# A change to a kernel

A Trainium2 kernel in raw Bass. Each change is traced through the code before it is run; then its result is given, and at the end why.

## The inputs

From the reference program:

~~~python
D_MODEL = 1024
BATCH = 1
SEQ = 512
DEPTH = 1
D_POOL = D_MODEL
POOL_GROUPS = 4
POOL_GROUP_DIM = D_POOL // POOL_GROUPS
POOL_WINDOWS = (2, 4, 8, 16)
D_MLSTM = D_MODEL
MLSTM_HEADS = 4
HEAD_DIM = D_MLSTM // MLSTM_HEADS
N_DIRS = 2
CONV_WIDTH = 5
CHUNK = 128
N_BRANCHES = 2
EPS = 1e-6
NEG_INIT = -1e30
SPLIT_SIZES = (D_POOL, D_POOL, D_MLSTM, D_MLSTM, D_MLSTM, D_MLSTM, D_MLSTM,
               2 * N_DIRS * MLSTM_HEADS, D_MODEL, D_MODEL)
D_IN = 2 * D_POOL + 5 * D_MLSTM + 2 * N_DIRS * MLSTM_HEADS + N_BRANCHES * D_MODEL
DEPTH_2 = 2
HEAD_DIM_2 = 64
A_Q_HEADS = 6
A_KV_HEADS = 2
WINDOW = 128
B_HEADS = 6
MOBA_BLOCK = 256
MOBA_TOPK = 3
MOBA_Q_CHUNK = 64
C_HEADS = 12
FOX_Q_BLOCK = 128
MEM_HEADS = 4
MEM_LEN = 256
EVEN_MIX = (A_Q_HEADS + B_HEADS + MEM_HEADS) * HEAD_DIM_2
ODD_MIX = (C_HEADS + MEM_HEADS) * HEAD_DIM_2
EVEN_IN = sum(EVEN_SPLIT)
ODD_IN = sum(ODD_SPLIT)
N_ALIBI = A_Q_HEADS + B_HEADS
NEG = -1e30
SCALE = HEAD_DIM_2 ** -0.5
def setup_inputs(seed=0):
    out = dict(first_inputs(seed))
    for name, value in second_inputs(seed + 1).items():
        if name != "x":
            out[name + "_2"] = value
    return out
def setup_inputs(seed=0):
    import zlib
    import numpy as np
    out = dict(_drawn_inputs(seed))
    spreads = {}
    factors = {'conv_qk_b': 8.0,
     'b_igate': 8.0,
     'e_norm_2': 8.0,
     'e_qk_norm_2': 8.0,
     'e_sinks_2': 5.937,
     'e_mem_norm_2': 8.0,
     'o_norm_2': 8.0,
     'o_qk_norm_2': 8.0,
     'o_mem_norm_2': 8.0}
    for name, (base, spread) in spreads.items():
        noise = np.random.default_rng([zlib.crc32(name.encode()), seed]).standard_normal(out[name].shape)
        drawn = base * np.exp(spread * noise) if base else spread * noise
        out[name] = __import__('jax').numpy.asarray(drawn.astype(out[name].dtype))
    for name, factor in factors.items():
        out[name] = (out[name] * factor).astype(out[name].dtype)
    return out
~~~

## The kernel

This version passes the check below. Parts that the changes do not touch are left out, as marked.

~~~python
from collections import namedtuple
from contextlib import ExitStack
import numpy as np
import concourse.bass as bass
from concourse import mybir
F32 = mybir.dt.float32
F32R = mybir.dt.float32r
ACT = mybir.ActivationFunctionType
ALU = mybir.AluOpType
AX = mybir.AxisListType
P = 128
D = 1024
KT = D // P
S = 512
TT = S // P
UC = 256
# ... lines 17 to 31 left out
MEM = 256
# ... lines 33 to 86 left out
def hybrid_block_then_two_attention_layers(nc, A, vecs_d, consts_d, out):
    stack = ExitStack()
    with stack:
        base = (nc.sbuf_base + 63) // 64 * 64
        K = 1024
        def at(name, shape, offset, dt=F32):
            return nc.alloc_sbuf_tensor_at(name, shape, dt, offset=base + offset)
        def sem(name):
            return stack.enter_context(nc.semaphore(name))
        HT, OP, RAW, WHI, WLO, R0, R1, R2, R3, R4, CST = (
            0, 32 * K, 64 * K, 80 * K, 96 * K, 112 * K, 128 * K, 144 * K, 160 * K, 177 * K, 193 * K)
        ht_hi = at("ht_hi", [P, KT, S], HT, F32R)
# ... lines 99 to 114 left out
        mkT = at("mkT", [P, 2, MEM], CST + 9 * K)
        mv = at("mv", [P, MT, MEM], CST + 11 * K)
        stats = at("stats", [P, 6, 64], CST + 13 * K)
# ... lines 118 to 120 left out
        xrow = at("xrow", [P, TT, D], R4)
        xnrow = at("xnrow", [P, TT, D], R0)
# ... lines 123 to 139 left out
        orow1 = at("orow1", [P, TT, D], R0)
        xagain = at("xagain", [P, TT, D], R1)
        gpost = at("gpost", [P, D], R2)
        junk = at("junk", [P, D], R2 + 4 * K)
# ... lines 144 to 162 left out
        acc = stack.enter_context(nc.psum_tensor("acc", [P, 4, S], F32))
# ... lines 164 to 176 left out
        acc_ready = sem("acc_ready")
        acc_free = sem("acc_evacuated")
# ... lines 179 to 185 left out
        xn_ready = sem("xn_ready")
        tr_ready = sem("tr_ready")
# ... lines 188 to 215 left out
        post_in = sem("post_in")
        post_ssq = sem("post_ssq")
# ... lines 218 to 246 left out
        plan = {}
        n_, a_ = 0, 0
        for name, units, accs in (("gates", 1, 1), ("u", 4, 4), ("za", 4, 4), ("mix", 1, 4), ("ga", 4, 4), ("pa", 4, 4),
                                  ("qk", 8, 8), ("v", 4, 4), ("ozb", 8, 8), ("gb", 4, 4), ("pb", 4, 4),
                                  ("wout", 4, 4), ("e_mem", 2, 2), ("e_qk", 6, 6), ("e_v", 2, 2),
                                  ("e_z", 4, 4), ("e_out", 4, 4), ("o_mem", 2, 2), ("o_f", 1, 1),
                                  ("o_qk", 7, 7), ("o_v", 3, 3), ("o_z", 4, 4), ("o_out", 4, 4)):
# ... lines 254 to 261 left out
        def pairs(eng, units, body, peel=0):
# ... lines 263 to 307 left out
        for L, q0 in enumerate((10, 12)):
# ... lines 309 to 318 left out
        def _(sp):
# ... lines 320 to 323 left out
            def load(view, col, n, slot):
                slot_free(n)
                for kh in range(2):
                    sp.dma_start(raw3[:, slot, 4 * kh:4 * kh + 4, :],
                                 view[:, 4 * kh:4 * kh + 4, bass.ds(col, UC)]).then_inc(w_loaded[slot], 16)
            def stage(name, view, col0, step=UC, peel=0):
                n0, _, units = plan[name]
                pairs(sp, units, lambda u, q: load(view, u * step + col0, u + n0, (n0 + q) % 2), peel)
            def halves(n, view, cols):
                slot_free(n)
                for half, col in enumerate(cols):
                    dst = raw3[:, n % 2, :, P * half:P * half + P]
# ... lines 336 to 339 left out
                    else:
                        sp.dma_start(dst, view[:, :, col:col + P]).then_inc(w_loaded[n % 2], 16)
            def narrow(n, view, col, width):
                slot_free(n)
                dst = raw[:, n % 2, 0:KT * width].rearrange("p (k c) -> p k c", k=KT)
# ... lines 345 to 348 left out
            for t in range(0, TT, 2):
                sp.dma_start(xrow[:, t, :], xv[:, t, :]).then_inc(x_in[t], 16)
# ... lines 351 to 363 left out
            with sp.Fori(0, HEADS) as h:
                load(W1, h * UC + COL_O, 2 * h + n, n % 2)
                load(W1, h * UC + COL_ZB, 2 * h + n + 1, (n + 1) % 2)
            stage("gb", W1, COL_GB)
            stage("pb", wview(A["w_proj_mlstm"][0]), 0)
            stage("wout", wview(A["w_out"][0]), 0)
# ... lines 370 to 384 left out
            for u in range(4):
                slot_free(n + u)
                cols = slice(UC * u, UC * u + UC)
                for e in range(2):
                    sp.dma_start(raw3[HD2 * e:HD2 * e + HD2, (n + u) % 2, 0:3, :],
                                 half_rows[e, :, :, cols]).then_inc(w_loaded[(n + u) % 2], 16)
                sp.dma_start(raw3[:, (n + u) % 2, 3:KT, :],
                             wview(A["e_w_out_2"][0])[:, 3:KT, cols]).then_inc(w_loaded[(n + u) % 2], 16)
# ... lines 393 to 396 left out
            for u in range(6):
                load(O_IN, CQ + UC * u, n + u, (n + u) % 2)
            load(O_IN, MQ, n + 6, (n + 6) % 2)
            n0 = plan["o_v"][0]
            for u in range(3):
                load(O_IN, CV + UC * u, n0 + u, (n0 + u) % 2)
# ... lines 403 to 410 left out
            for u, heads in enumerate(((0, 1, 2), (), (3, 4, 5, 6), (7, 8))):
# ... lines 412 to 414 left out
                load(O_IN, Z + UC * u, n, n % 2)
# ... lines 416 to 419 left out
            for u in range(4):
                sp.wait_ge(acc_free, plan["o_out"][1] + u + 1)
                sp.dma_start(outv[:, :, UC * u:UC * u + UC], xrow[:, :, UC * u:UC * u + UC]).then_inc(stored, 16)
            sp.wait_ge(stored, 64)
        @block.gpsimd
        def _(pool):
            step = Steps(pool, pool_step)
            def split(n, slot, loads, a_before):
                pool.wait_ge(w_loaded[slot], loads)
                if a_before is not None:
                    pool.wait_ge(acc_ready, a_before * 2 + 2)
                pool.sem_inc(units_begun, 1)
                nc.gpsimd.tensor_scalar(whi[:, slot, :], raw[:, slot, :], 1.0, 1.0, ALU.mult, ALU.mult).then_inc(w_hi, 1)
# ... lines 433 to 435 left out
            def split_narrow(n, a_before, width, groups):
                slot = n % 2
                pool.wait_ge(w_loaded[slot], loaded(n))
                if a_before is not None:
                    pool.wait_ge(acc_ready, 2 * (a_before + 1))
                nc.gpsimd.memset(whi[:, slot, 0:KT * P].bitcast(F32), 0.0)
                step(nc.gpsimd.memset(wlo[:, slot, 0:KT * P].bitcast(F32), 0.0))
# ... lines 443 to 487 left out
        def _(act):
            step = Steps(act, act_step)
            xv = A["x"][0].rearrange("(t p) d -> p t d", p=P)
            for t in range(1, TT, 2):
                act.dma_start(xrow[:, t, :], xv[:, t, :]).then_inc(x_in[t], 16)
# ... lines 493 to 496 left out
            seen = {"rssq": 0, "rvar": 0, "tr": 0, "hi": 0, "hn": 0, "exp": 0}
            def squares(src, dst, tiles, col, wait):
                for t in range(tiles):
                    wait(t)
                    nc.scalar.activation(dst[:, t, :], src[:, t, :], ACT.Square,
                                         accum_out=small[:, col + t:col + t + 1]).then_inc(rssq_ready, 1)
# ... lines 503 to 509 left out
            def heads_of_transposes(gain, dst, cols, bank=tr_bank):
                for k in range(KT):
                    seen["tr"] += 1
                    act.wait_ge(tr_ready, seen["tr"])
                    nc.scalar.activation(dst[:, k, :], bank(k)[:, 0:cols], ACT.Copy,
                                         scale=V(gain, k)).then_inc(tr_hi, 1)
            def head(src, dst):
                seen["hi"] += 1
                act.wait_ge(t_ready, seen["hi"])
                nc.scalar.activation(dst, src, ACT.Copy).then_inc(hi_ready, 1)
            def evac(a, s, half, dst, func, **kw):
                act.wait_ge(acc_ready, a * 2 + 1 + half)
                ins = nc.scalar.activation(dst, acc[:, 2 * s + half:2 * s + half + 1, :], func, **kw)
                if half:
                    ins.then_inc(acc_free, 1)
            def stage(name, dst, func, bias=None, peel=0):
                _, a0, units = plan[name]
                act.wait_ge(acc_free, a0)
                def body(u, q):
                    for half in range(2):
                        kw = {} if bias is None else {"bias": Vd(*bias, u * 2 + half)} if len(bias) == 1 else \
                            {"bias": Vd(bias[0], u * 2 + half + bias[1])}
                        evac(u + a0, (a0 + q) % 2, half, dst[:, bass.ds(u * 2 + half, 1), :], func, **kw)
# ... lines 533 to 535 left out
            squares(xrow, xnrow, TT, 0, lambda t: act.wait_ge(x_in[t], 16))
            act.wait_ge(vecs_in, 16)
            heads_of_transposes("pre_g", ht_hi, S, first_bank)
            def softplus_of_minus_abs(src, tmp):
                step(nc.scalar.activation(tmp, src, ACT.Abs))
                step(nc.scalar.activation(tmp, tmp, ACT.Exp, scale=-1.0))
# ... lines 542 to 544 left out
            _, a0, units = plan["u"]
            act.wait_ge(acc_free, a0)
            for u in range(units):
                for half in range(2):
                    evac(a0 + u, (a0 + u) % 2, half, uT[:, 2 * u + half:2 * u + half + 1, PAD:PAD + S], ACT.Copy)
# ... lines 550 to 563 left out
            _, a0, units = plan["qk"]
            def qk_body(u, q, first=False):
                for half in range(2):
# ... lines 567 to 569 left out
                    evac(u + a0, (a0 + q) % 2, half, cpad[:, slot:slot + 1, 2:2 + S], ACT.Copy)
            def qk_silu(u, q):
                for half in range(2):
                    slot = 2 * q + half
                    act.wait_ge(conv_ready, u * 2 + half + 1)
                    nc.scalar.activation(qkT[:, bass.ds(u * 2 + half, 1), :], cacc[:, slot:slot + 1, :], ACT.Silu,
# ... lines 576 to 587 left out
            _, a0, units = plan["v"]
            def v_body(u, q):
                s = (a0 + q) % 2
                for half in range(2):
                    act.wait_ge(acc_ready, u * 2 + 2 * a0 + 1 + half)
                    ins = nc.scalar.activation(vrow[:, 2 * half:2 * half + 2, bass.ds(u * VW, HD)],
                                               acc[:, 2 * s + half, :].rearrange("p (t c) -> p t c", t=2), ACT.Copy)
# ... lines 595 to 606 left out
            _, a0, _ = plan["ozb"]
            decays()
            for h in range(HEADS):
# ... lines 610 to 613 left out
                for t in range(TT):
# ... lines 615 to 620 left out
                    nc.scalar.activation(hfwd[:, t % 2, :], aux[:, b, 0:HD], ACT.Copy,
                                         scale=small[:, 16 + 2 * (t % 2):17 + 2 * (t % 2)]).then_inc(hf_ready, 1)
                    act.wait_ge(hb_ready, i + 1)
                    nc.scalar.activation(hsq[:], hrow[:, t, :], ACT.Square,
                                         accum_out=small[:, t:t + 1]).then_inc(hssq_ready, 1)
                act.wait_ge(hssq_ready, TT * (h + 1))
                step(nc.scalar.activation(small[:, 4:8], small[:, 0:4], ACT.Ln, scale=1.0 / HD, bias=V("eps")))
                nc.scalar.activation(small[:, 8:12], small[:, 4:8], ACT.Exp, scale=-0.5).then_inc(hrs_ready, 1)
                if h + 1 < HEADS:
                    decays()
                a += 1
                for half in range(2):
                    act.wait_ge(acc_ready, 2 * a + 1 + half)
                    bank = acc[:, 2 * (a % 2) + half, :]
                    nc.scalar.activation(bank, bank, ACT.Silu).then_inc(zb_ready, 1)
            for j in range(KT):
                head(ogT[:, j, :], op_hi[:, j, :])
            memv = A["mem_2"][0].rearrange("(t p) d -> p t d", p=P)
            act.dma_start(memrow[:], memv).then_inc(mem_in, 16)
            act.dma_start(masks2[:], consts_d[:, 2 * P + 2 * S:]).then_inc(masks2_in, 16)
            stage("gb", gbT, ACT.Sigmoid, ("b_merge", KT))
            squares(memrow, memn, MT, 20, lambda t: act.wait_ge(mem_in, 16))
            for j in range(KT):
                head(mergedT[:, j, :], ht_hi[:, j, :])
            act.dma_start(xagain[:], xv).then_inc(post_in, 16)
# ... lines 646 to 668 stand in the diff
                n = seen["hn"] + ahead + half
                act.wait_ge(acc_ready, 2 * a + 1 + half)
                if n >= 2:
                    act.wait_ge(sq_split, n - 1)
                nc.scalar.activation(hn_sq[:, n % 2, 0:cols], acc[:, 2 * (a % 2) + half, 0:cols], ACT.Square).then_inc(sq_ready, 1)
            def head_norm_rsqrt(cols):
                n0 = seen["hn"]
                for n in (n0, n0 + 1):
                    act.wait_ge(ssq_ready, n + 1)
                    if n >= 2:
                        act.wait_ge(hn_done, n - 1)
                    nc.scalar.activation(hn_rs[:, n % 2, 0:cols], aux[:, n % 2, 0:cols], ACT.Ln, scale=1.0 / HD2,
                                         bias=V("eps")).then_inc(ln_done, 1)
                for n in (n0, n0 + 1):
                    act.wait_ge(ln_done, n + 1)
                    nc.scalar.activation(hn_rs[:, n % 2, 0:cols], hn_rs[:, n % 2, 0:cols], ACT.Exp, scale=-0.5).then_inc(rs_ready, 1)
                seen["hn"] += 2
            def value_rows(a, dst, tiles, u):
                act.wait_ge(acc_free, a)
                for half in range(2):
                    act.wait_ge(acc_ready, 2 * a + 1 + half)
                    src = acc[:, 2 * (a % 2) + half, :]
                    if tiles == TT:
                        ins = nc.scalar.activation(dst[:, 2 * half:2 * half + 2, UC * u:UC * u + UC],
                                                   src.rearrange("p (t c) -> p t c", t=2), ACT.Copy)
                    else:
                        ins = nc.scalar.activation(dst[:, half, :], src[:, 0:UC], ACT.Copy)
                    if half:
                        ins.then_inc(acc_free, 1)
# ... lines 698 to 710 stand in the diff
                    softplus_of_minus_abs(frow[0:C_HEADS, 0, :], frow[0:C_HEADS, 1, :])
                _, a0, units = plan[name + "_qk"]
                for u in range(units):
                    for half in range(2):
                        head_norm_squares(a0 + u, half, S, 2 if u else 0)
                    if u:
                        head_norm_rsqrt(S)
                _, a0, units = plan[name + "_v"]
                for u in range(units):
                    value_rows(a0 + u, vv, TT, u)
                    if u == 0:
                        head_norm_rsqrt(S)
                az = plan[name + "_z"][1]
                jobs = JOBS[L]
                for i in range(len(jobs) + 7):
                    if L == 0 and i == 52:
                        act.dma_start(memrow[:], memv).then_inc(mem_in, 16)
                    if i < len(jobs):
                        job = jobs[i]
                        g = jobs_done + i
                        act.wait_ge(nm_ready, g + 1)
                        tile = pr[:, i % 4, 0:job.keys]
# ... lines 733 to 735 left out
                        nc.scalar.activation(tile, src, ACT.Exp, scale=-1.0, bias=stats[:, 1, i:i + 1],
                                             accum_out=stats[:, 2, i:i + 1]).then_inc(pr_ready, 1)
                        if job.sink is not None:
                            nc.scalar.activation(stats[:, 3, i:i + 1], V("sinks", job.sink), ACT.Exp,
                                                 scale=-1.0, bias=stats[:, 1, i:i + 1]).then_inc(es_ready, 1)
                    if 1 <= i <= len(jobs):
# ... lines 742 to 744 left out
                        nc.scalar.activation(tile, tile, ACT.Copy, scale=stats[:, 4, k:k + 1]).then_inc(norm_ready, 1)
                    if z_due(i) is not None:
                        hu = z_due(i)
                        act.wait_ge(acc_ready, 2 * az + hu + 1)
                        if hu >= 2:
                            act.wait_ge(lo_ready, 32 + 8 * L + hu - 1)
                        nc.scalar.activation(zT[:, hu % 2, :], acc[:, hu % 2, :], ACT.Tanh, scale=0.5).then_inc(th_ready, 1)
# ... lines 752 to 755 left out
                if L == 0:
                    squares(memrow, memn, MT, 20, lambda t: act.wait_ge(mem_in, 32))
                    heads_of_transposes("o_mem", memT[1][0], MEM)
        @block.vector
        def _(dve):
            step = Steps(dve, dve_step)
            seen = {"rssq": 0, "rsd": 0, "tr": 0, "t": 0, "lo": 0, "hn": 0, "arg": 0, "aT": 0}
            v = nc.vector
            def normalise(src, dst, tiles, col):
                for t in range(tiles):
                    c = small[:, col + t:col + t + 1]
                    seen["rssq"] += 1
                    dve.wait_ge(rssq_ready, seen["rssq"])
                    v.tensor_scalar(c, c, 1.0 / D, EPS, ALU.mult, ALU.add).then_inc(rvar_ready, 1)
                    if t:
                        scale_rows(src, dst, t - 1, col)
                scale_rows(src, dst, tiles - 1, col)
            def scale_rows(src, dst, t, col):
# ... lines 774 to 776 left out
                step(v.reciprocal(c, c))
                v.tensor_scalar(dst[:, t, :], src[:, t, :], c, None, ALU.mult).then_inc(xn_ready, 1)
            def rests_of_transposes(gain, hi, lo, cols, bank=tr_bank):
                for k in range(KT):
                    seen["tr"] += 1
                    dve.wait_ge(tr_hi, seen["tr"])
                    v.scalar_tensor_tensor(lo[:, k, :], bank(k)[:, 0:cols], V(gain, k),
                                           hi[:, k, :].bitcast(F32), ALU.mult, ALU.subtract).then_inc(tr_lo, 1)
# ... lines 785 to 793 left out
            step(v.memset(uT[:, :, PAD + S:UW], 0.0))
            normalise(xrow, xnrow, TT, 0)
            dve.wait_ge(vecs_in, 16)
            rests_of_transposes("pre_g", ht_hi, ht_lo, S, first_bank)
            G = lambda i, lo=0, hi=64: grow[lo:hi, i, :]
            dve.wait_ge(acc_ready, 2)
            v.tensor_scalar(G(0), acc[0:64, 0, :], vecs[0:64, VC["b_i"]:VC["b_i"] + 1], None, ALU.add)
            v.tensor_copy(G(1), acc[64:128, 0, :]).then_inc(acc_free, 1)
# ... lines 802 to 805 left out
            step(v.scalar_tensor_tensor(G(1), G(1), 0.0, G(2), ALU.min, ALU.subtract))
            step(v.tensor_tensor_scan(G(3), G(1), G(1), 0.0, ALU.add, ALU.bypass))
            v.tensor_copy(G(4, 0, 32), G(3, 0, 32))
            step(v.tensor_tensor(G(4, 32, 64), G(1, 32, 64), G(3, 32, 64), ALU.subtract))
            step(v.tensor_tensor(G(5), G(0), G(4), ALU.subtract))
            v.tensor_tensor_scan(rowmax[0:32, :], G(5, 0, 32), G(5, 0, 32), FLOOR, ALU.max, ALU.bypass)
            back = G(5, 32, 64)[:, ::-1]
            step(v.tensor_tensor_scan(rowmax[32:64, ::-1], back, back, FLOOR, ALU.max, ALU.bypass))
            v.tensor_tensor(G(5, 64, 128), G(4), rowmax[:], ALU.add).then_inc(gm_ready, 1)
            _, a0, units = plan["u"]
            for g, w in enumerate(WINDOWS):
                dve.wait_ge(acc_free, a0 + g + 1)
                for j in (2 * g, 2 * g + 1):
                    u = uT[:, j, :]
                    src, margin = u, 1
                    step(v.tensor_tensor(win_s[:, 0, 1:UW], u[:, 0:UW - 1], u[:, 1:UW], ALU.add))
                    cur, lo, hi, shift = 0, 1, UW, 1
                    while 2 * shift < w:
                        lo, hi = lo + shift, hi - shift
                        step(v.tensor_tensor(win_s[:, 1 - cur, lo:hi], win_s[:, cur, lo - shift:hi - shift],
# ... lines 826 to 830 left out
                    step(v.tensor_tensor(ends, ends, edge, ALU.mult))
                    if j >= 4:
                        dve.wait_ge(hi_ready, j - 3)
                    tile_written(v.scalar_tensor_tensor(win_t[:, j % 4, :], sums, 1.0 / w, u[:, PAD:PAD + S],
                                                        ALU.mult, ALU.subtract))
# ... lines 836 to 844 left out
            for name, j in (("e_qk", 0), ("e_qk", 2), ("e_qk", 4), ("o_qk", 0), ("o_qk", 2)):
                step(v.tensor_scalar(V(name, j), V(name, j), -HD2 ** -0.5, None, ALU.mult))
            step(v.tensor_scalar(V("sinks", 0, A_HEADS), V("sinks", 0, A_HEADS), -1.0, None, ALU.mult))
            _, a0, _ = plan["mix"]
            dve.wait_ge(acc_free, a0)
            for g in range(4):
                s = (a0 + g) % 2
                dve.wait_ge(acc_ready, 2 * (a0 + g + 1))
                for half in range(2):
                    j = 2 * g + half
                    dve.wait_ge(hi_ready, 8 + j - 3)
                    tile_written(v.scalar_tensor_tensor(win_t[:, j % 4, :], acc[:, 2 * s + half, :], V("pool_scale", j),
                                                        zaT[:, j, :], ALU.mult, ALU.mult))
                dve.wait_ge(t_ready, seen["t"])
                dve.sem_inc(acc_free, 1)
                for j in (2 * g, 2 * g + 1):
                    rest(win_t[:, j % 4, :], op_hi[:, j, :], op_lo[:, j, :])
            _, a0, units = plan["pa"]
            dve.wait_ge(acc_free, a0)
            def pa_body(u, q):
                for half in range(2):
                    dve.wait_ge(acc_ready, u * 2 + 2 * a0 + 1 + half)
                    m = mergedT[:, bass.ds(u * 2 + half, 1), :]
                    b = 2 * ((a0 + q) % 2) + half
                    ins = v.tensor_tensor(m, acc[:, b:b + 1, :], m, ALU.mult)
# ... lines 870 to 872 left out
            _, a0, units = plan["qk"]
            dve.wait_ge(acc_free, a0)
            v.memset(cpad[:, :, 0:2], 0.0)
            step(v.memset(cpad[:, :, 2 + S:CW], 0.0))
            def conv(u, q, first=False):
                dve.wait_ge(acc_free, u + a0 + 1)
                for half in range(2):
# ... lines 880 to 884 left out
                    step(v.tensor_scalar(out_, cpad[:, slot, 0:S], tap(0), None, ALU.mult))
                    for k in range(1, TAPS):
                        ins = v.scalar_tensor_tensor(out_, cpad[:, slot, k:k + S], tap(k), out_, ALU.mult, ALU.add)
                        if k < TAPS - 1:
                            step(ins)
# ... lines 890 to 896 left out
            step.loop(units // 2 - 1, 4 * (TAPS - 1), conv_pair)
            step(v.memset(vrow[:, :, :].rearrange("p t (h c) -> p t h c", h=HEADS)[:, :, :, HD:VW], 1.0))
# ... lines 899 to 909 left out
            def probabilities(h):
# ... lines 911 to 913 left out
                for j in range(TT):
# ... lines 915 to 917 left out
                    for d in range(2):
# ... lines 919 to 921 left out
                        ins = v.scalar_tensor_tensor(prob[:, d, j, lo:hi], aux[:, 2 + j % 2, lo:hi], HD ** -0.5,
                                                     decay[:, n % 4, 0:hi - lo], ALU.mult, ALU.mult)
# ... lines 924 to 926 left out
            _, a0, _ = plan["ozb"]
            for h in range(HEADS):
                for t in range(TT):
# ... lines 930 to 935 left out
                    step(v.tensor_tensor(small[:, c:c + 2], small[:, c:c + 2], floorc[:, t, :, h], ALU.max))
# ... lines 937 to 939 left out
                    v.scalar_tensor_tensor(hrow[:, t, :], aux[:, b + 1, 0:HD], small[:, c + 1:c + 2], hfwd[:, t % 2, :],
                                           ALU.mult, ALU.add).then_inc(hb_ready, 1)
                dve.wait_ge(hrs_ready, h + 1)
                for t in range(TT):
                    ins = v.tensor_scalar(hrow[:, t, :], hrow[:, t, :], small[:, 8 + t:9 + t], None, ALU.mult)
# ... lines 945 to 949 left out
                for half in range(2):
                    dve.wait_ge(zb_ready, 2 * h + half + 1)
                    og = ogT[:, 2 * h + half, :]
                    ins = v.tensor_tensor(og, acc[:, 2 * (a % 2) + half, :], og, ALU.mult)
                ins.then_inc(acc_free, 1)
                dve.wait_ge(acc_free, a + 1)
                for e in range(2):
                    j = 2 * h + e
                    dve.wait_ge(hT_ready, j + 1)
                    tile_written(v.scalar_tensor_tensor(ogT[:, j, :], aux[:, e, :], V("mlstm_g", j), ogT[:, j, :],
                                                        ALU.mult, ALU.mult))
            for j in range(KT):
                rest(ogT[:, j, :], op_hi[:, j, :], op_lo[:, j, :])
            normalise(memrow, memn, MT, 20)
            _, a0, units = plan["pb"]
            dve.wait_ge(acc_free, a0)
            for u in range(units):
                for half in range(2):
                    j = 2 * u + half
                    dve.wait_ge(acc_ready, 2 * (a0 + u) + 1 + half)
                    ins = v.tensor_tensor(gbT[:, j, :], acc[:, 2 * ((a0 + u) % 2) + half, :], gbT[:, j, :], ALU.mult)
                    if half:
                        ins.then_inc(acc_free, 1)
                        dve.wait_ge(acc_free, a0 + u + 1)
                    else:
                        step(ins)
                    tile_written(v.tensor_tensor(mergedT[:, j, :], mergedT[:, j, :], gbT[:, j, :], ALU.add))
                for j in (2 * u, 2 * u + 1):
                    rest(mergedT[:, j, :], ht_hi[:, j, :], ht_lo[:, j, :])
            rests_of_transposes("e_mem", *memT[0], MEM)
            dve.wait_ge(masks2_in, 16)
# ... lines 981 to 1014 stand in the diff
            def head_norm_scale(n, a, dst, gain):
                dve.wait_ge(acc_free, a + 1)
                dve.wait_ge(rs_ready, n + 1)
                v.scalar_tensor_tensor(dst, dst, gain, hn_rs[:, n % 2, 0:dst.shape[-1]],
                                       ALU.mult, ALU.mult).then_inc(hn_done, 1)
# ... lines 1020 to 1030 stand in the diff
                if L:
                    a = plan["o_f"][1]
                    step(v.memset(csum[:], 0.0))
                    dve.wait_ge(acc_ready, 2 * (a + 1))
                    dve.wait_ge(acc_free, a)
                    R = lambda i: frow[0:C_HEADS, i, :]
                    v.tensor_copy(R(0), acc[0:C_HEADS, 2 * (a % 2), :]).then_inc(acc_free, 1)
                    dve.wait_ge(acc_free, a + 1)
                    v.tensor_scalar(R(0), R(0), vecs[0:C_HEADS, VC["o_bf"]:VC["o_bf"] + 1], None, ALU.add).then_inc(gate_rows, 1)
                    dve.wait_ge(gate_rows, 2)
                    dve.wait_ge(gate_exp, 2)
                    step(v.scalar_tensor_tensor(R(1), R(0), 0.0, R(1), ALU.min, ALU.subtract))
                    step(v.tensor_tensor_scan(R(2), R(1), R(1), 0.0, ALU.add, ALU.bypass))
                    v.tensor_copy(csum[0:C_HEADS, :], R(2)).then_inc(csum_ready, 1)
                _, a0, units = plan[name + "_qk"]
                def scale_unit(u):
                    for half in range(2):
                        j = 2 * u + half
                        head_norm_scale(seen["hn"] - 2 + half, a0 + u, qk[:, j, :], V(name + "_qk", QK_GAINS[L][j]))
                for u in range(units):
                    for half in range(2):
                        head_norm_raw(a0 + u, half, qk[:, 2 * u + half, :])
                    if u:
                        scale_unit(u - 1)
                    seen["hn"] += 2
                scale_unit(units - 1)
                jobs = JOBS[L]
                az = plan[name + "_z"][1]
                DIST, WINDOW = masks2[:, 0:S], masks2[:, S + P:S + P + 2 * WIN]
                for i in range(len(jobs) + 8):
                    if i < len(jobs):
                        job, g = jobs[i], done + i
                        logits = logit_bank(i)[:, 0:job.keys]
                        least = stats[:, 1, i:i + 1]
                        if job.bias is not None:
# ... lines 1066 to 1070 left out
                            else:
                                full = DIST if kind == "dist" else WINDOW
                                tile = bias_h[:, job.slot, 0:full.shape[-1]]
                                if job.t == 0:
                                    step(v.tensor_scalar(tile, full, slope, None, ALU.mult))
                            width = tile.shape[-1]
# ... lines 1077 to 1079 left out
                            ins = v.tensor_tensor_reduce(out=pr[:, i % 4, 0:job.keys], in0=logits,
                                                         in1=tile[:, width - job.keys:width], scale=1.0, scalar=-FLOOR,
                                                         op0=ALU.add, op1=ALU.min, accum_out=least)
# ... lines 1083 to 1085 left out
                        if job.sink is not None:
                            step(ins)
                            ins = v.tensor_scalar(least, least, V("sinks", job.sink), None, ALU.min)
                        ins.then_inc(nm_ready, 1)
                    if 1 <= i <= len(jobs):
                        k = i - 1
                        dve.wait_ge(pr_ready, done + k + 1)
                        if jobs[k].sink is not None:
                            dve.wait_ge(es_ready, k + 1)
                            step(v.tensor_tensor(stats[:, 2, k:k + 1], stats[:, 2, k:k + 1], stats[:, 3, k:k + 1], ALU.add))
                        v.reciprocal(stats[:, 4, k:k + 1], stats[:, 2, k:k + 1]).then_inc(ri_ready, 1)
# ... lines 1097 to 1102 left out
                    if z_due(i) is not None:
                        hu = z_due(i)
                        dve.wait_ge(th_ready, 8 * L + hu + 1)
                        tile = zT[:, hu % 2, :]
                        ins = v.scalar_tensor_tensor(tile, tile, 1.0, acc[:, hu % 2, :], ALU.add, ALU.mult)
# ... lines 1108 to 1113 left out
                    if i >= 13 and (i - 13) % KT == 0 and i < len(jobs) + 7:
# ... lines 1115 to 1118 left out
                        else:
                            dve.wait_ge(z_half, 4 * L + j // 2 + 1)
                        tile_written(v.scalar_tensor_tensor(zT[:, j % 2, :], out_bank(j), 0.5, zT[:, j % 2, :],
                                                            ALU.mult, ALU.mult))
# ... lines 1123 to 1126 left out
                if L == 0:
                    normalise(memrow, memn, MT, 20)
                _, a0, units = plan[name + "_out"]
                def residual(u, q):
                    for half in range(2):
                        dve.wait_ge(acc_ready, u * 2 + 2 * a0 + 1 + half)
                        rows = xrow[:, 2 * half:2 * half + 2, bass.ds(u * UC, UC)]
                        bank = acc[:, 2 * ((a0 + q) % 2) + half, :].rearrange("p (t c) -> p t c", t=2)
                        ins = v.tensor_tensor(rows, bank, rows, ALU.add)
                        if half:
                            ins.then_inc(acc_free, 1)
                for u in range(units):
                    residual(u, u % 2)
                    if L == 0 and u == 0:
                        rests_of_transposes("o_mem", *memT[1], MEM)
        @block.tensor
        def _(pe):
            seen = {"xn": 0, "tr": 0, "hn": 0, "aT": 0}
# ... lines 1145 to 1153 left out
            def by_channels(n, a, s, b, x_hi, x_lo, cols=S):
                unit_waits(n, a)
                for half in range(2):
                    channel_half(s, b, half, x_hi, x_lo, cols)
            def channel_half(s, b, half, x_hi, x_lo, cols=S, tiles_split=None):
                for k in range(KT):
                    if tiles_split is not None and half == 0:
                        next_tile(tiles_split, k)
                    c = k * UC + half * P
                    ins = product(acc[:, 2 * b + half, 0:cols], whi[:, s, c:c + P], wlo[:, s, c:c + P],
                                  x_hi[:, k, :], x_lo[:, k, :], k == 0, k == KT - 1)
                ins.then_inc(acc_ready, 1)
            def by_rows(n, a, s, b, x_hi, x_lo, tiles=TT):
                unit_waits(n, a)
                per = tiles // 2
                for t in range(tiles):
                    out_ = acc[:, 2 * b + t // per, UC * (t % per):UC * (t % per) + UC]
                    for k in range(KT):
                        ins = product(out_, x_hi[:, k, P * t:P * t + P], x_lo[:, k, P * t:P * t + P],
                                      whi[:, s, k * UC:k * UC + UC], wlo[:, s, k * UC:k * UC + UC], k == 0, k == KT - 1)
                    if t % per == per - 1:
                        ins.then_inc(acc_ready, 1)
            def rows_as_tiles_come(n, a, s, b, x_hi, x_lo, rests_before, tiles=range(KT)):
                if tiles[0] == 0:
                    unit_waits(n, a)
                for k in tiles:
                    pe.wait_ge(lo_ready, rests_before + k + 1)
                    for t in range(TT):
                        ins = product(acc[:, 2 * b + t // 2, UC * (t % 2):UC * (t % 2) + UC],
                                      x_hi[:, k, P * t:P * t + P], x_lo[:, k, P * t:P * t + P],
                                      whi[:, s, k * UC:k * UC + UC], wlo[:, s, k * UC:k * UC + UC],
                                      k == 0 and t % 2 == 0, k == KT - 1 and t % 2 == 1)
                        if k == KT - 1 and t % 2:
                            ins.then_inc(acc_ready, 1)
# ... lines 1188 to 1200 left out
            def row_transpose(t, k):
                return nc.tensor.transpose(aux[:, k % 4, P * t:P * t + P], xnrow[:, t, P * k:P * k + P], ident[:])
            def next_tile(before, k):
                if 1 <= k and k + 3 < KT:
                    for t in range(TT):
                        ins = row_transpose(t, k + 3)
                    ins.then_inc(tr_ready, 1)
                pe.wait_ge(tr_lo, before + k + 1)
            def transposes(rows, tiles):
                seen["xn"] += tiles
                pe.wait_ge(xn_ready, seen["xn"])
                for k in range(KT):
                    if seen["tr"] >= 4:
                        pe.wait_ge(tr_lo, seen["tr"] - 3)
                    for t in range(tiles):
                        ins = nc.tensor.transpose(aux[:, k % 4, P * t:P * t + P], rows[:, t, P * k:P * k + P], ident[:])
                    ins.then_inc(tr_ready, 1)
                    seen["tr"] += 1
            pe.wait_ge(ident_in, 16)
            for t in range(TT):
                seen["xn"] += 1
                pe.wait_ge(xn_ready, seen["xn"])
                for k in range(KT):
                    ins = nc.tensor.transpose(first_bank(k)[:, P * t:P * t + P], xnrow[:, t, P * k:P * k + P], ident[:])
                    if t == TT - 1:
                        ins.then_inc(tr_ready, 1)
            seen["tr"] += KT
            pe.wait_ge(w_split, 1)
            for k in range(KT):
                pe.wait_ge(tr_lo, k + 1)
                ins = product(acc[:, 0, :], whi[:, 0, P * k:P * k + P], wlo[:, 0, P * k:P * k + P],
                              ht_hi[:, k, :], ht_lo[:, k, :], k == 0, k == KT - 1)
            ins.then_inc(acc_ready, 2)
            stage("u", by_channels, ht_hi, ht_lo, peel=1)
# ... lines 1235 to 1238 left out
            stage("za", by_channels, ht_hi, ht_lo)
            n, a0, _ = plan["mix"]
            pe.wait_ge(lo_ready, 8)
            for g in range(4):
                unit_waits(n, a0 + g)
                for m in range(2):
                    for kk in range(2):
                        c = (2 * g + kk) * UC + P * m
                        ins = product(acc[:, 2 * ((a0 + g) % 2) + m, :], whi[:, n % 2, c:c + P], wlo[:, n % 2, c:c + P],
                                      op_hi[:, 2 * g + kk, :], op_lo[:, 2 * g + kk, :], kk == 0, kk == 1)
                    ins.then_inc(acc_ready, 1)
            stage("ga", by_channels, ht_hi, ht_lo)
            pe.wait_ge(lo_ready, 16)
            stage("pa", by_channels, op_hi, op_lo)
            stage("qk", by_channels, ht_hi, ht_lo)
            stage("v", by_rows, ht_hi, ht_lo)
# ... lines 1255 to 1296 left out
            n0, a0, _ = plan["ozb"]
# ... lines 1298 to 1300 left out
            for h in range(HEADS):
                n, a = n0 + 2 * h, a0 + 2 * h
                unit_waits(n, a)
                channel_half(n % 2, a % 2, 0, ht_hi, ht_lo)
# ... lines 1305 to 1308 left out
                channel_half(n % 2, a % 2, 1, ht_hi, ht_lo)
# ... lines 1310 to 1312 left out
                channel_half(n % 2, a % 2, 0, ht_hi, ht_lo)
                if h + 1 < HEADS:
                    scores(h + 1)
                channel_half(n % 2, a % 2, 1, ht_hi, ht_lo)
                if h + 1 < HEADS:
                    score_tiles(h + 1, (2, 3))
            output_transposes(HEADS - 1)
            stage("gb", by_channels, ht_hi, ht_lo)
            pe.wait_ge(lo_ready, 24)
            stage("pb", by_channels, op_hi, op_lo)
            rows_stage("wout", ht_hi, ht_lo, 24, 0)
            def sum_squares(cols):
                n = seen["hn"]
                pe.wait_ge(sq_split, n + 1)
                if n >= 2:
                    pe.wait_ge(ln_done, n - 1)
                mm(aux[:, n % 2, 0:cols], bones_r[:], hn_hi[:, n % 2, 0:cols], start=True, stop=False)
                mm(aux[:, n % 2, 0:cols], bones_r[:], hn_lo[:, n % 2, 0:cols], start=False, stop=True).then_inc(ssq_ready, 1)
                seen["hn"] += 1
            done = 0
            for L, name in enumerate("eo"):
                qk, vv = LAYERS[L]
                pe.wait_ge(tr_lo, seen["tr"])
                if L == 0:
# ... lines 1337 to 1350 stand in the diff
                    n, a, _ = plan["o_f"]
                    unit_waits(n, a)
                    for k in range(KT):
                        next_tile(split_before, k)
                        ins = product(acc[:, 2 * (a % 2), :], whi[:, n % 2, P * k:P * k + P],
                                      wlo[:, n % 2, P * k:P * k + P], ht_hi[:, k, :], ht_lo[:, k, :], k == 0, k == KT - 1)
                    ins.then_inc(acc_ready, 2)
                n0, a0, units = plan[name + "_qk"]
                for u in range(units):
                    if L or u:
                        if u == 0:
                            sum_squares(MEM)
                            sum_squares(MEM)
                        by_channels(n0 + u, a0 + u, (n0 + u) % 2, (a0 + u) % 2, ht_hi, ht_lo)
                    else:
                        unit_waits(n0, a0)
                        for half in range(2):
                            channel_half(n0 % 2, a0 % 2, half, ht_hi, ht_lo, S, split_before)
                        sum_squares(MEM)
                        sum_squares(MEM)
                    if u:
                        sum_squares(S)
                        sum_squares(S)
                n0, a0, units = plan[name + "_v"]
                for u in range(units):
                    by_rows(n0 + u, a0 + u, (n0 + u) % 2, (a0 + u) % 2, ht_hi, ht_lo)
# ... lines 1377 to 1379 left out
                def z_product(i):
                    u, half, k = i // (2 * KT), i // KT % 2, i % KT
                    n0, a0, _ = plan[name + "_z"]
                    n, a = n0 + u, a0 + u
                    if k == 0 and half == 0:
                        pe.wait_ge(w_split, n + 1)
                        if u:
                            pe.wait_ge(z_half, 4 * L + u)
                    if k == 0 and half and u:
                        pe.wait_ge(acc_free, a)
                    c = k * UC + half * P
                    ins = product(acc[:, half, :], whi[:, n % 2, c:c + P], wlo[:, n % 2, c:c + P],
                                  ht_hi[:, k, :], ht_lo[:, k, :], k == 0, k == KT - 1)
                    if k == KT - 1:
                        ins.then_inc(acc_ready, 1)
                jobs = JOBS[L]
                n_out, a_out, _ = plan[name + "_out"]
                pe.wait_ge(acc_free, plan[name + "_z"][1])
                pe.wait_ge(hn_done, seen["hn"])
                for i in range(len(jobs) + 5):
                    if i < len(jobs):
# ... lines 1401 to 1404 left out
                        keysT = mkT if job.bias is None else qk
# ... lines 1406 to 1422 left out
                    if i == len(jobs) + 2:
                        pe.wait_ge(acc_free, a_out)
                        pe.wait_ge(pr_ready, done + len(jobs))
                        rows_as_tiles_come(n_out, a_out, n_out % 2, a_out % 2, op_hi, op_lo, 32 + 8 * L, range(0, 3))
                    if i >= 6 and i % 2 == 0:
# ... lines 1428 to 1431 left out
                        if job.t == 0 and (L or j >= 2):
                            pe.wait_ge(t_ready, 31 + 8 * L + j)
# ... lines 1434 to 1440 left out
                rows_stage(name + "_out", op_hi, op_lo, 32 + 8 * L, 1 if L == 0 else None, 3)
def columns(v):
    return np.ascontiguousarray(np.reshape(v, (-1, P)).T)
def pack(inputs):
    vecs = np.zeros((P, NVEC), np.float32)
    def put(name, block, rows=slice(None)):
        vecs[rows, VC[name]:VC[name] + block.shape[1]] = block
# ... lines 1448 to 1457 left out
    for half in range(2):
        put("e_qk", inputs["e_qk_norm_2"][0].T, slice(HD2 * half, HD2 * half + HD2))
        put("o_qk", inputs["o_qk_norm_2"][0].T, slice(HD2 * half, HD2 * half + HD2))
        put("b_i", inputs["b_igate"][0, half][:, None], slice(32 * half, 32 * half + HEADS))
        put("b_f", inputs["b_fgate"][0, half][:, None], slice(32 * half, 32 * half + HEADS))
    put("sinks", np.broadcast_to(inputs["e_sinks_2"][0][None, :], (P, A_HEADS)))
    put("o_bf", inputs["o_b_f_2"][0][:, None], slice(0, C_HEADS))
# ... lines 1465 to 1469 left out
def kernel(**inputs):
# ... lines 1471 to 1477 left out
    aps = {k: nc.dram_tensor(k + "_dram", a.shape, F32, kind="ExternalInput").ap() for k, a in arrays.items()}
# ... lines 1479 to 1482 left out
~~~

## The check

Each version is built for the chip and then run in the instruction-level simulator with its race detector on. The run must end, and the outputs must be finite and agree with the reference within bounds. A version can fail by a data race, a semaphore race, a deadlock, NaN or inf, wrong values, a read of memory that it has not written, or a refusal by the build. The simulator fills memory that was never written with NaN and refuses most reads of bytes that still belong to an earlier tile.

## Change 1, to the kernel above

~~~diff
--- before.py
+++ after.py
@@ -646,23 +646,14 @@
             act.dma_start(gpost[:], A["norm_post_g"][0:1, :].to_broadcast([P, D])).then_inc(post_in, 16)
             heads_of_transposes("e_mem", memT[0][0], MEM)
             _, a0, units = plan["wout"]
-            act.wait_ge(acc_free, a0)
-            def wout_body(u, q):
-                s = (a0 + q) % 2
-                for half in range(2):
-                    act.wait_ge(acc_ready, u * 2 + 2 * a0 + 1 + half)
-                    ins = nc.scalar.activation(orow1[:, 2 * half:2 * half + 2, bass.ds(u * UC, UC)],
-                                               acc[:, 2 * s + half, :].rearrange("p (t c) -> p t c", t=2), ACT.Copy)
-                    if half:
-                        ins.then_inc(acc_free, 1)
-                act.wait_ge(acc_free, u + a0 + 1)
+            for u in range(units):
                 for t in range(TT):
-                    nc.scalar.activation(junk[:, UC * t:UC * t + UC], orow1[:, t, bass.ds(u * UC, UC)], ACT.Square,
-                                         accum_out=stats[:, 5, bass.ds(u + units * t, 1)]).then_inc(post_ssq, 1)
-            for u in range(units):
-                if u:
-                    act.wait_ge(post_ssq, TT * u)
-                wout_body(u, u % 2)
+                    act.wait_ge(acc_ready, 2 * (a0 + u) + 1 + t // 2)
+                    bank = acc[:, 2 * ((a0 + u) % 2) + t // 2, :]
+                    c = UC * (t % 2)
+                    nc.scalar.activation(junk[:, UC * t:UC * t + UC], bank[:, c:c + UC], ACT.Square,
+                                         accum_out=stats[:, 5, units * t + u:units * t + u + 1]).then_inc(post_ssq, 1)
+                act.wait_ge(post_ssq, TT * (u + 1))
             act.wait_ge(post_var, 1)
             nc.scalar.activation(small[:, 0:4], small[:, 0:4], ACT.Sqrt).then_inc(post_sd, 1)
             def head_norm_squares(a, half, cols, ahead=0):
@@ -698,13 +689,17 @@
             jobs_done = 0
             for L, name in enumerate("eo"):
                 qk, vv = LAYERS[L]
+                _, a0, _ = plan[name + "_mem"]
+                if L == 0:
+                    for half in range(2):
+                        head_norm_squares(a0, half, MEM)
                 squares(xrow, xnrow, TT, 0,
                         lambda t: act.wait_ge(*((x_rows, t + 1) if L == 0 else (acc_free, plan["e_out"][1] + 4))))
-                _, a0, _ = plan[name + "_mem"]
-                for half in range(2):
-                    head_norm_squares(a0, half, MEM)
+                if L:
+                    for half in range(2):
+                        head_norm_squares(a0, half, MEM)
+                heads_of_transposes(name + "_norm", ht_hi, S)
                 value_rows(a0 + 1, mv, MT, 0)
-                heads_of_transposes(name + "_norm", ht_hi, S)
                 head_norm_rsqrt(MEM)
                 if L:
                     act.wait_ge(gate_rows, 2)
@@ -981,34 +976,39 @@
             v.tensor_copy(causal_r[:], masks2[:, S:S + P])
             v.tensor_copy(bones_r[:], bones[:])
             v.tensor_copy(ident_r[:], ident[:]).then_inc(masks_r, 1)
-            def post_gain(u):
+            _, a0, units = plan["wout"]
+            dve.wait_ge(post_in, 32)
+            dve.wait_ge(acc_free, a0)
+            for u in range(units):
+                cols = slice(UC * u, UC * u + UC)
                 for t in range(TT):
-                    cols = slice(UC * u, UC * u + UC)
-                    ins = v.tensor_tensor(orow1[:, t, cols], orow1[:, t, cols], gpost[:, cols], ALU.mult)
-                return ins
-            dve.wait_ge(post_in, 32)
-            for u in range(3):
+                    dve.wait_ge(acc_ready, 2 * (a0 + u) + 1 + t // 2)
+                    bank = acc[:, 2 * ((a0 + u) % 2) + t // 2, :]
+                    c = UC * (t % 2)
+                    ins = v.tensor_tensor(orow1[:, t, cols], bank[:, c:c + UC], gpost[:, cols], ALU.mult)
+                step(ins)
                 dve.wait_ge(post_ssq, TT * (u + 1))
-                post_gain(u)
-            dve.wait_ge(post_ssq, TT * 4)
+                dve.sem_inc(acc_free, 1)
             step(v.reduce_sum(small[:, 0:4], stats[:, 5, 0:16].rearrange("p (t u) -> p t u", t=TT), AX.X))
             v.tensor_scalar(small[:, 0:4], small[:, 0:4], 1.0 / D, EPS, ALU.mult, ALU.add).then_inc(post_var, 1)
-            step(post_gain(3))
             dve.wait_ge(post_sd, 1)
             step(v.reciprocal(small[:, 4:8], small[:, 0:4]))
             for t in range(TT):
                 v.scalar_tensor_tensor(xrow[:, t, :], orow1[:, t, :], small[:, 4 + t:5 + t], xagain[:, t, :],
                                        ALU.mult, ALU.add).then_inc(x_rows, 1)
-            def head_norm_raw(a, half, dst):
+            def head_norm_raw(a, half, dst, split_now=True):
                 n = seen["hn"] + half
                 dve.wait_ge(sq_ready, n + 1)
                 dve.wait_ge(acc_free, a)
                 ins = v.tensor_copy(dst, acc[:, 2 * (a % 2) + half, 0:dst.shape[-1]])
                 if half:
                     ins.then_inc(acc_free, 1)
+                if split_now:
+                    head_norm_split(half, dst.shape[-1])
+            def head_norm_split(half, cols):
+                n = seen["hn"] + half
                 if n >= 2:
                     dve.wait_ge(ssq_ready, n - 1)
-                cols = dst.shape[-1]
                 step(v.tensor_copy(hn_hi[:, n % 2, 0:cols], hn_sq[:, n % 2, 0:cols]))
                 v.tensor_tensor(hn_lo[:, n % 2, 0:cols], hn_sq[:, n % 2, 0:cols], hn_hi[:, n % 2, 0:cols].bitcast(F32),
                                 ALU.subtract).then_inc(sq_split, 1)
@@ -1020,11 +1020,19 @@
             done = 0
             for L, name in enumerate("eo"):
                 qk, _ = LAYERS[L]
-                normalise(xrow, xnrow, TT, 0)
                 a0 = plan[name + "_mem"][1]
-                for half in range(2):
-                    head_norm_raw(a0, half, mkT[:, half, :])
+                if L == 0:
+                    for half in range(2):
+                        head_norm_raw(a0, half, mkT[:, half, :], split_now=False)
+                    normalise(xrow, xnrow, TT, 0)
+                else:
+                    normalise(xrow, xnrow, TT, 0)
+                    for half in range(2):
+                        head_norm_raw(a0, half, mkT[:, half, :])
                 rests_of_transposes(name + "_norm", ht_hi, ht_lo, S)
+                if L == 0:
+                    for half in range(2):
+                        head_norm_split(half, MEM)
                 for half in range(2):
                     head_norm_scale(seen["hn"] + half, a0, mkT[:, half, :], V(name + "_qk", 5 if L == 0 else 3))
                 seen["hn"] += 2
@@ -1337,14 +1345,18 @@
                     pe.wait_ge(masks_r, 1)
                 n0, a0, _ = plan[name + "_mem"]
                 by_channels(n0, a0, n0 % 2, a0 % 2, *memT[L], MEM)
+                def first_transposes(rows):
+                    for t in rows:
+                        seen["xn"] += 1
+                        pe.wait_ge(xn_ready, seen["xn"])
+                        for k in range(4):
+                            ins = row_transpose(t, k)
+                            if t == TT - 1:
+                                ins.then_inc(tr_ready, 1)
+                early = range(0, 2 * L)
+                first_transposes(early)
                 by_rows(n0 + 1, a0 + 1, (n0 + 1) % 2, (a0 + 1) % 2, *memT[L], MT)
-                for t in range(TT):
-                    seen["xn"] += 1
-                    pe.wait_ge(xn_ready, seen["xn"])
-                    for k in range(4):
-                        ins = row_transpose(t, k)
-                        if t == TT - 1:
-                            ins.then_inc(tr_ready, 1)
+                first_transposes(range(len(early), TT))
                 split_before = seen["tr"]
                 seen["tr"] += KT
                 if L:
~~~

### Trace

1. The diff, in order.
 - ACT wout: the copy to `orow1` is gone. `Square` now reads the `acc` bank directly, writes `junk` and `stats[:, 5]`, and increments `post_ssq`. The `acc_free` wait and increment are gone.
 - ACT layer start: for L=0, `head_norm_squares` moves ahead of `squares`. `heads_of_transposes` moves ahead of `value_rows` in both layers.
 - DVE wout: `tensor_tensor` reads the `acc` bank and `gpost`, writes `orow1`, and DVE increments `acc_free`.
 - DVE `head_norm_raw` is divided. For L=0 the raw copy precedes `normalise` and the split follows `rests_of_transposes`.
 - PE: `first_transposes`. For L=1, rows 0 and 1 go before the memory-value `by_rows`.

2. Numbers from the plan. The accs sum to `a0` = 49 for wout, 53 for e_mem, 55 for e_qk, 67 for e_out, 71 for o_mem and 73 for o_f. Wout unit u uses banks `2*((49+u)%2)+half`: u=0 banks 2, 3; u=1 banks 0, 1; u=3 banks 0, 1.

3. Does the `acc_free` count still hold? DVE increments it in pb up to 49 and waits for 49. It then executes `dve.sem_inc(acc_free, 1)` once per unit, giving 50 to 53. ACT makes no increment there. `head_norm_raw` waits for 53 and gives 54, and `value_rows(54)` waits for 54 and gives 55. The count is intact.

4. Can PE overwrite a bank while ACT still squares it? At u=0, DVE runs `step(ins)`, then waits `post_ssq` >= 4, then increments. ACT increments `post_ssq` on each Square, so both readers are finished. At u=2 the value is 12 and at u=3 it is 16. Reuse of the pair is closed by that wait.

5. Are the statistics complete? The columns are `units*t+u`: t=0 gives 0..3 and t=3 gives 12..15, so all 16 are written. The final wait of 16 precedes `reduce_sum`. `junk` is reused only after ACT's own wait `TT * (u + 1)`. The gain is now applied from PSUM while the sum of squares is taken from the ungained bank, as the formula had it. `gpost` is covered by `post_in` >= 32. Each tensor_tensor has one PSUM and one SBUF input, which is legal.

6. Are the two readers of one bank ordered with each other? At u=0, t=0, ACT executes `act.wait_ge(acc_ready, 2 * (a0 + u) + 1 + t // 2)`, that is 99, then Square on bank 2, columns 0..255. DVE executes the same wait, 99, then `v.tensor_tensor(orow1[:, t, cols], bank[:, c:c + UC], ...)` on bank 2, columns 0..255. Both cover 128 partitions, hence all four quadrants. ACT does not wait for DVE before this read. DVE's `post_ssq` wait comes only after all four of its reads: the loop order is four tensor_tensors, `step(ins)`, then `dve.wait_ge(post_ssq, TT * (u + 1))`.

7. Can other waits separate them by accident? Before wout, ACT has run `heads_of_transposes("e_mem")`, and DVE has run the matching rests, the `masks2_in` wait and the casts. At u=1, ACT resumes on its own `post_ssq` 4 and `acc_ready` 101; DVE resumes on `post_ssq` 4 and the same `acc_ready` 101. Both are therefore released by one PE increment whenever PE is the slower. At u=3 both wait for 105 and then read bank 0. Nothing orders the pair in any unit. The Trainium skill's PSUM page states that ScalarE reading with VectorE reading on the same bank and quadrant raises `PSUM_COLLISION`, reads against reads included, and that colliding readers mostly get wrong data. The removed code had ACT alone read these banks. This is an unordered bank conflict.

8. How do neighbouring shared banks compare? `head_norm_raw` puts `dve.wait_ge(sq_ready, n + 1)` before its copy from the bank that ACT squared. The Tanh and `zT` pair has `th_ready`, and the transposes have `tr_hi`. Those reads are ordered, and the moved raw copy keeps its `sq_ready` wait.

9. Does the L=0 reorder deadlock? PE gives `acc_ready` 107 and 108 from e_mem. ACT squares them, DVE copies and gives `acc_free` 54. PE's e_qk unit 0 (a=55, banks 2, 3) needs those banks released, which 54 does. ACT heads k=4..7 need PE transposes issued by `next_tile` in that unit. DVE rests then run, next the split, which gives `sq_split` 1 and 2, and PE runs `sum_squares` after unit 0. `value_rows(54)` comes after the heads, and PE needs its increment to 55 only beyond unit 0. No cycle appears.

10. Does the L=1 reorder deadlock? PE waits `xn_ready` for rows 0 and 1 before `by_rows(72)`. Those rows need only ACT squares, released by `acc_free` 71, and DVE `normalise`; neither depends on unit 72. The aux banks were released by the `tr_lo` wait. Of the `acc_free` releases, PE in o_f needs only DVE's release of 71. DVE waits for 73, which ACT gives after its heads, and those heads are fed by `next_tile` in o_f. This closes.

11. Does the early `hn_sq` write hit live bytes? At L=0 it now precedes the `x_rows` waits, while DVE may still read `orow1` and `xagain`. The address of `hn_sq` is on left-out lines, so this stays undecided and carries no weight.

12. Weighing. Semaphore counts, release of banks and progress all close. The certain structural fault is step 6: in every wout unit ACT and DVE read the same bank and quadrants on one shared release, with no edge between them. It would be met first, before any output exists. The remaining doubt is whether the detector counts two reads as a bank conflict. The forecast is a PSUM bank conflict reported as a data race.

Verdict before the run: it fails with a data race (chance of passing: 36 in 100).

### Result

The version failed with a data race.

~~~text
PsumBankConflict: PSUM bank conflict (core 0): DVE READ(acc) and the earlier Activation READ(acc) both use PSUM bank 2, partitions 0-31, and nothing orders them: the earlier instruction is Activation instruction #254 and engine DVE is only synchronized with Activation instructions through #252.
Prior Instruction I-1810 : ACT Activation wait:S[acc_ready]>=99 out=[dt.float32@junk_94_set+256:[[1024, 128], [1, 256]], dt.float32@stats_68_set+324:[[384, 128], [1, 1]]] in=[dt.float32@acc_set+1280:[[2048, 128], [1, 256]], 0, 1, 0] func=ActivationFunctionType.Square  update:S[post_ssq]++1
Current Instruction I-3846 : DVE TensorTensor wait:S[acc_ready]>=99 out=[dt.float32@orow1_91_set:[[4096, 128], [1, 256]]] in=[dt.float32@acc_set+1024:[[2048, 128], [1, 256]], dt.float32@gpost_93_set:[[1024, 128], [1, 256]]] op=AluOpType.mult 
~~~

## Trying a fix

Step 6 found it: DVE I-3846 and ACT I-1810 both wait `acc_ready` >= 99 and read PSUM bank 2, quadrant 0-31, unordered. DVE's gain multiply needs a wait on `post_ssq` covering both Squares of its bank: 4u+2 for the first half, 4u+4 for the second.

~~~diff
--- before.py
+++ after.py
@@ -984,4 +984,5 @@
                 for t in range(TT):
                     dve.wait_ge(acc_ready, 2 * (a0 + u) + 1 + t // 2)
+                    dve.wait_ge(post_ssq, TT * u + 2 * (t // 2) + 2)
                     bank = acc[:, 2 * ((a0 + u) % 2) + t // 2, :]
                     c = UC * (t % 2)
~~~

The waits run 2, 2, 4, 4, then 6 up to 16, so ACT has left each bank before DVE reads it. ACT returns to a pair only after DVE's `acc_free` and PE's refill. ACT waits for no DVE result inside wout, so no cycle forms. The main risk is a hidden one: the early `hn_sq` write at L=0, whose address is on left-out lines. Chance of passing: 77 in 100.

The patched version passed the check.

The run confirms that the wait clears the reported conflict and that nothing it hid fails the check; the patched version was not run on a chip. The patch cures the fault and gives up only the overlap of the two readers on one bank. The forecast's "ACT waits for no DVE result inside wout" holds of direct waits only: from unit 2, ACT's `acc_ready` wait rests on PE, and through PE likely on DVE's `acc_free` (the body of PE's wait is left out). No cycle follows, since DVE's release of a unit needs no Square of a later unit.

## Why change 1 failed

The rule that decides the case comes from the message and from the Trainium skill's PSUM page: two engines on one bank and quadrant at once collide, reads against reads and disjoint columns included. By that page a chip would be harmed when the reads coincide: `PSUM_COLLISION` and mostly wrong data.

Before the change ACT alone read the wout banks. It copied them to `orow1`, and DVE's multiply read `orow1` in SBUF after waiting for `post_ssq`.

The trace in hindsight. The forecast was right. Step 6 decided it, and step 7 added the PSUM rule. The result settles step 12's doubt: the detector does count two reads. Steps 9 and 10 lean on `unit_waits`, whose body is left out, and step 11 left the address of `hn_sq` open. The patch alters none of those places, and the patched version passed the check.

To carry over. When a second engine is made to read an accumulator bank directly, check that one of the two readers waits for the other's completion before its own read, not merely before the bank is released. Reads by two engines of one PSUM bank and quadrant need an order, even at disjoint columns.
